# A change to a kernel

A Trainium2 kernel in raw Bass. Each change is traced through the code before it is run; then its result is given, and at the end why.

## The inputs

From the reference program:

~~~python
D_MODEL = 1024
BATCH = 1
SEQ = 1024
DEPTH = 1
HEAD_DIM = 64
ATT_GROUPS = ((128, 1), (512, 4), (2048, 16))
HEADS_PER_GROUP = 4
N_ATT_HEADS = HEADS_PER_GROUP * len(ATT_GROUPS)
ATT_WIDTH = N_ATT_HEADS * HEAD_DIM
ATT_MERGED = HEADS_PER_GROUP * HEAD_DIM
BLK = 128
POOL_WINDOWS = (2, 4, 8, 16)
POOL_GROUP_WIDTH = 3 * D_MODEL // 16
POOL_WIDTH = POOL_GROUP_WIDTH * len(POOL_WINDOWS)
D_FF = 4 * D_MODEL
N_IN = 3 * ATT_WIDTH + POOL_WIDTH + 2 * D_MODEL
NORM_EPS = 1e-6
ALIBI_MAX_BIAS = 8.0
GRID_W = 64
N_ATT_HEADS_2 = 8
ATT_HEAD_DIM = 64
D_ATT = N_ATT_HEADS_2 * ATT_HEAD_DIM
WIN_H_MAX = 8
WIN_W = 16
Q_BLOCK_W = 16
KV_BLOCK_W = Q_BLOCK_W + WIN_W
N_COL_BLOCKS = GRID_W // Q_BLOCK_W
D_REC = D_MODEL
N_REC_BLOCKS = 16
REC_BLOCK = D_REC // N_REC_BLOCKS
CONV_W = 4
LRU_C = 8.0
N_DIR = 2
D_FF_2 = 4 * D_MODEL
EPS = 1e-6
D_IN = 3 * D_ATT + 2 * D_REC + 2 * D_MODEL
SPLITS = [int(v) for v in np.cumsum([D_ATT, D_ATT, D_ATT, D_REC, D_REC, D_MODEL])]
def setup_inputs(seed=0):
    out = dict(first_inputs(seed))
    for name, value in second_inputs(seed + 1).items():
        if name != "x":
            out[name + "_2"] = value
    return out
def setup_inputs(seed=0):
    import zlib
    import numpy as np
    out = dict(_drawn_inputs(seed))
    spreads = {}
    factors = {'norm_mix_g': 4.162, 'norm_mlp_g': 3.072, 'rpb_2': 64.0, 'b_rg_a_2': 8.0, 'b_rg_i_2': 8.0}
    for name, (base, spread) in spreads.items():
        noise = np.random.default_rng([zlib.crc32(name.encode()), seed]).standard_normal(out[name].shape)
        drawn = base * np.exp(spread * noise) if base else spread * noise
        out[name] = __import__('jax').numpy.asarray(drawn.astype(out[name].dtype))
    for name, factor in factors.items():
        out[name] = (out[name] * factor).astype(out[name].dtype)
    return out
~~~

## The kernel

This version passes the check below. Parts that the changes do not touch are left out, as marked.

~~~python
from contextlib import ExitStack
import numpy as np
import concourse.bass as bass
from concourse import mybir
F32 = mybir.dt.float32
FR = mybir.dt.float32r
ALU = mybir.AluOpType
ACT = mybir.ActivationFunctionType
AXX = mybir.AxisListType.X
P = 128
S = 1024
D = 1024
KT = D // P
HC = 512
EPS = 1e-6
KB = 1024
N_PAIR1 = 6
DIL = (1, 4, 16)
SLOPE = [2.0 ** (-8.0 * (h + 1) / 12) for h in range(12)]
PW = 96
WINDOWS = (2, 4, 8, 16)
REC_ORDER = (0, 1, 6, 2, 3, 4, 5, 7)
N_PAIR2 = 4
COL_START = (0, 8, 24, 32)
NEG = -1e30
BIG = 1e30
UNITS_PER_PAIR = 16
VEC = {}
_n = 0
for _name, _w in (("g_mix", 8), ("g_mlp", 8), ("g_fin", 8), ("g_ln1", 8), ("g_ln2", 8), ("g_lnf", 8),
                  ("b_in", 44), ("conv_w", 32), ("conv_b", 8), ("b_rg", 32), ("lam", 16), ("p_scale", 8)):
    VEC[_name] = _n
    _n += _w
NVEC = _n
AHEAD = 4
EXTRA = 4
U_ATT1, U_POOL, U_MRG1, U_OUT, U_MLP = 3 * N_PAIR1 + EXTRA, 8, 32, 8, 64
U_ATT2, U_GAT0, U_GATT, U_REC, U_MRG2 = 3 * N_PAIR2 + EXTRA + 1, 3, 6, 25, 15
SPREADS = (1, 2, 4, 5, 6)
class Stage:
    def __init__(self, u, t, a, d):
        self.u, self.t, self.a, self.d = u, t, a, d
STAGES = {}
_u = _t = _a = _d = 0
for _name, _nu, _na, _nd in (
        ("att1", U_ATT1, U_ATT1, 0), ("pool", U_POOL, 0, 12), ("mrg1", U_MRG1, 0, 32), ("out1", U_OUT, 0, 8),
        ("mlp1", U_MLP, 0, 96), ("att2", U_ATT2, U_ATT2, 0), ("gat0", U_GAT0, 0, 5), ("gatt", U_GATT, 3, 3),
        ("rec", U_REC, 49, 0), ("mrg2", U_MRG2, 7, 8), ("out2", U_OUT, 0, 8), ("mlp2", U_MLP, 0, 96)):
    STAGES[_name] = Stage(_u, _t, _a, _d)
    _u, _t, _a, _d = _u + _nu, _t + _na + _nd, _a + _na, _d + _nd
N_UNITS = _u
def build(nc, xT, wstream, vecs, consts, mask2, bias2, outT, x2):
    ctx = ExitStack()
    with ctx:
        base = (nc.sbuf_base + 31) // 32 * 32
        A0 = base
        B0 = A0 + 64 * KB
        G0 = B0 + 64 * KB
        Z0 = G0 + 32 * KB
        T0 = Z0 + 8 * KB + 64
        W0 = T0 + 16 * KB + 64
        C0 = W0 + 24 * KB
        def at(name, shape, off, dt=F32):
            return nc.alloc_sbuf_tensor_at(name, shape, dt, offset=off)
        a_hi = at("a_hi", [P, KT, S], A0, FR)
        a_lo = at("a_lo", [P, KT, S], A0 + 32 * KB, FR)
        b_hi = at("b_hi", [P, KT, S], B0, FR)
        b_lo = at("b_lo", [P, KT, S], B0 + 32 * KB, FR)
        res = at("res", [P, KT, S], G0)
        zt = at("zt", [P, 2, S], Z0)
        w_raw = at("w_raw", [P, 2, S], W0)
        w_hi = at("w_hi", [P, 2, S], W0 + 8 * KB, FR)
        w_lo = at("w_lo", [P, 2, S], W0 + 16 * KB, FR)
        sq = at("sq", [P, 2, S], T0)
        sqsum = at("sqsum", [P, S], T0 + 8 * KB)
        diag = at("diag", [P, KT, P], T0 + 12 * KB)
        sqsum_g = at("sqsum_g", [P, S], Z0)
        sq_g = at("sq_g", [P, S], Z0 + 4 * KB)
        diag_r = at("diag_r", [P, KT, P], T0)
        og = at("og", [P, N_PAIR1, S], B0)
        qkv1 = at("qkv1", [P, 2, 3, S], B0 + 24 * KB)
        vtok1 = at("vtok1", [P, 2, 8, P], B0 + 48 * KB)
        sm1 = at("sm1", [P, 3, 256], T0)
        pt1 = at("pt1", [P, 2, 256], T0 + 3 * KB)
        mrow = at("mrow", [4, 3, S], B0 + 24 * KB)
        lrow = at("lrow", [4, 3, S], B0 + 36 * KB)
        mmin = at("mmin", [4, S], B0 + 48 * KB)
        den = at("den", [4, S], B0 + 52 * KB)
        mg = at("mg", [P, 2, S], B0 + 56 * KB)
        mgt = at("mgt", [P, 2, HC], B0 + 48 * KB)
        att1_hi = at("att1_hi", [P, 2, S], T0, FR)
        att1_lo = at("att1_lo", [P, 2, S], T0 + 8 * KB, FR)
        PADL = 8
        SP_ = S + PADL
        win = at("win", [P, 2, SP_], Z0)
        att2_hi = at("att2_hi", [P, 4, S], B0, FR)
        att2_lo = at("att2_lo", [P, 4, S], B0 + 16 * KB, FR)
        qk2 = at("qk2", [P, 2, 2, S], B0 + 32 * KB)
        v2 = at("v2", [P, 4, HC], B0 + 48 * KB)
        o2 = at("o2", [P, 2, S], B0 + 56 * KB)
        vtok2 = at("vtok2", [P, 2, 16, P], G0)
        tg01 = at("tg01", [P, 2, S], B0 + 48 * KB)
        tg23 = at("tg23", [P, 2, S], B0 + 32 * KB)
        braw = at("braw", [P, 6, HC], G0 + 16 * KB)
        msk = at("msk", [P, 6, 384], T0)
        bm = at("bm", [P, 4, 384], T0 + 9 * KB + 512)
        sm2 = at("sm2", [P, 3, 384], Z0)
        pt2 = at("pt2", [P, 2, 384], Z0 + 4 * KB + 512)
        rec = at("rec", [P, KT, S], B0)
        R0 = B0 + 32 * KB
        uh = at("uh", [P, S], R0, FR)
        ul = at("ul", [P, S], R0 + 4 * KB, FR)
        th = at("th", [P, 4, S], R0 + 8 * KB)
        uc = at("uc", [P, 2, S], R0 + 24 * KB)
        URW = S + 8
        y_in = at("y_in", [P, 2, S], Z0)
        tm = at("tm", [P, 2, S], T0 + 4 * URW)
        gt = at("gt", [P, S], T0 + 4 * URW + 8 * KB)
        r_hi = at("r_hi", [P, KT, S], R0, FR)
        r_lo = at("r_lo", [P, KT, S], B0, FR)
        off = [C0]
        def const(name, shape):
            n = 4 * int(np.prod(shape[1:]))
            h = at(name, shape, off[0])
            off[0] += (n + 31) // 32 * 32
            return h
        vec = const("vec", [P, NVEC])
        cst = const("cst", [P, 128 + 256 + 128 + 256 + 64])
        ident, dist0, dist2 = cst[:, 0:128], cst[:, 128:384], cst[:, 384:512]
        sel = cst[0:4, 512:768].rearrange("p (a m) -> p a m", a=2)
        invc = cst[:, 768:832].rearrange("p (g t) -> p g t", g=4)
        ones = const("ones", [P, 128])
        mhalf = const("mhalf", [P, 8])
        tick = const("tick", [P, 1])
        warm = const("warm", [P, 1])
        first16 = const("first16", [P, 16])
        gate_b = const("gate_b", [P, 1])
        negm = const("negm", [P, 96])
        lsum = const("lsum", [P, 96])
        rl = const("rl", [P, 96])
# ... lines 141 to 151 left out
        ps = [ctx.enter_context(nc.psum_tensor(f"ps{i}", [P, 2, HC], F32)) for i in range(2)]
        pa = ctx.enter_context(nc.psum_tensor("pa", [P, 4, HC], F32))
        def pair(t):
            return ps[t % 2]
        def pair_flat(t, n=P):
            return ps[t % 2][0:n].rearrange("p c n -> p (c n)")
        def normed(k):
            return (zt[:, 0], zt[:, 1], sq[:, 1], sqsum[:])[k % 4]
        def group_out(g, o):
            out = pa[0:PW, 2 * o:2 * o + 2] if g % 2 else ps[(STAGES["pool"].t + 4 + o) % 2][0:PW]
            return out.rearrange("p c n -> p (c n)")
        sems = {}
        def sem(name):
            if name not in sems:
                sems[name] = ctx.enter_context(nc.semaphore(name))
            return sems[name]
# ... lines 168 to 170 left out
        def V(name, i=0, n=1):
            return vec[:, VEC[name] + i:VEC[name] + i + n]
        block = ctx.enter_context(nc.Block())
        def load_unit(sp, u, slot, first=False):
            if not first:
                sp.wait_ge(s_wlo, u - 1)
            sp.dma_start(w_raw[:, slot:slot + 1], wstream[:, bass.ds(u, 1)]).then_inc(s_w[slot], 16)
        def split_hi(act, u, slot, half_u, t_free):
            act.wait_ge(s_w[slot], 16 * (half_u + 1))
            if t_free is not None:
                act.wait_ge(s_mm, t_free)
            nc.scalar.activation(w_hi[:, slot], w_raw[:, slot], ACT.Copy).then_inc(s_whi, 1)
        def split_lo(dve, u, slot, t_free):
            dve.wait_ge(s_whi, u + 1)
            if t_free is not None:
                dve.wait_ge(s_mm, t_free)
            nc.vector.tensor_tensor(w_lo[:, slot], w_raw[:, slot], w_hi[:, slot].bitcast(F32),
                                    ALU.subtract).then_inc(s_wlo, 1)
        def product(slot, out, xh, xl, k, first, last, kk=None, m=P, wofs=None, kp=P):
            kk = k if kk is None else kk
            wofs = kk * P if wofs is None else wofs
            mm = None
            for n, (w, x) in enumerate(((w_hi, xh), (w_hi, xl), (w_lo, xh))):
                for c in range(2):
                    mm = nc.tensor.matmul(out[0:m, c], w[0:kp, slot, wofs:wofs + m],
                                          x[0:kp, k, c * HC:(c + 1) * HC],
                                          start=first and n == 0, stop=last and n == 2)
            return mm
        def unit8(pe, u, slot, t, xh, xl, m=P, kp=P, nk=KT):
            pe.wait_ge(s_wlo, u + 1)
            mm = None
            for k in range(nk):
                mm = product(slot, pair(t), xh, xl, k, k == 0, k == nk - 1, m=m, kp=kp)
            mm.then_inc(s_mm, 1)
        @block.sync
        def _(sp):
            sp.dma_start(vec[:], vecs).then_inc(sem("s_vec"), 16)
            load_unit(sp, 0, 0, True)
            for k in range(KT):
                sp.dma_start(res[:, k], xT[k * P:(k + 1) * P]).then_inc(sem(f"s_x{k}"), 16)
            sp.dma_start(cst[:], consts).then_inc(sem("s_cst"), 16)
            load_unit(sp, 1, 1, True)
            def units(u0, u1):
                with sp.Fori(u0 // 2, u1 // 2) as i:
                    for slot in range(2):
                        load_unit(sp, 2 * i + slot, slot)
            def out_stage(b, src):
                st = STAGES[f"out{b}"]
                for n in range(KT):
                    if n >= 2:
                        sp.wait_ge(s_outD, st.d + n - 1)
                    else:
                        sp.wait_ge(sem(f"s_msplit{b}"), KT)
                    sp.dma_start(zt[:, n % 2], src[n * P:(n + 1) * P]).then_inc(sem(f"s_xr{b}{n % 2}"), 16)
                    load_unit(sp, st.u + n + 2, n % 2)
# ... lines 226 to 241 left out
        def tile_of(idx):
            return idx // 8, idx // 4 % 2, idx // 8 * 4 + idx % 4
        def has_prev(g, i):
            return (g == 0 and i > 0) or (g == 1 and i % 2 == 1)
        def stat(x, b, j):
            p, idx = divmod(j, UNITS_PER_PAIR)
            _, hh, i = tile_of(idx)
            c = 32 * (p // 2) + 4 * i + 2 * (p % 2) + hh if b == 1 else j
            return x[:, c:c + 1]
        def width(b, j):
            p, idx = divmod(j, UNITS_PER_PAIR)
            if b == 2:
                return 384
            return 256 if has_prev(p // 2, tile_of(idx)[2]) else 128
        VB = {1: 2, 2: 4}
        NP_ = {1: N_PAIR1, 2: N_PAIR2}
        V_STEP = 9
        FILL = 9
        def unit_at(b, t):
            for m in range(AHEAD, 3 * NP_[b] + EXTRA):
                if (48 * (m + 1 - AHEAD) - 1) // FILL == t:
                    return m
            return None
# ... lines 265 to 269 left out
            def norm_power(i, out=rstd, mean=ms):
                pool.wait_ge(sem("s_ms"), i + 1)
                nc.gpsimd.tensor_tensor(out[:], mean[:], mhalf[:], ALU.pow).then_inc(sem("s_rstd"), 1)
            def norm_lo():
                for k in range(1, KT, 2):
                    pool.wait_ge(sem("s_nh"), k + 1)
                    nc.gpsimd.tensor_tensor(a_lo[:, k], normed(k), a_hi[:, k].bitcast(F32),
                                            ALU.subtract).then_inc(sem("s_nlo"), 1)
# ... lines 278 to 344 left out
            def u_lo(c):
                pool.wait_ge(sem("s_uh"), c + 1)
                if c:
                    pool.wait_ge(s_mm, STAGES["rec"].t + 6 * c + 1)
                nc.gpsimd.tensor_tensor(ul[:], uc[:, c % 2], uh[:].bitcast(F32), ALU.subtract).then_inc(sem("s_ul"), 1)
# ... lines 350 to 360 left out
        def _(act):
            def square(n, k):
                if k == 0:
                    if n:
                        act.wait_ge(sem("s_stat"), n)
                elif k >= 3:
                    act.wait_ge(sem("s_sqs"), 7 * n + k - 2)
                nc.scalar.activation(sqsum[:] if k == 0 else sq[:, k % 2], res[:, k], ACT.Square
                                     ).then_inc(sem("s_sq"), 1)
            def copy_rb(n):
                act.wait_ge(sem("s_bc"), SPREADS[n])
                nc.scalar.activation(rb[:], pa[:, 2:4].rearrange("p c n -> p (c n)"), ACT.Copy
                                     ).then_inc(sem("s_rb"), 1)
            def norm_hi():
                for k in range(KT):
                    act.wait_ge(sem("s_nd"), k + 1)
                    nc.scalar.activation(a_hi[:, k], normed(k), ACT.Copy).then_inc(sem("s_nh"), 1)
            def attention(b):
# ... lines 379 to 437 left out
                def v_out(n):
                    p, bt = divmod(n, VB[b])
                    act.wait_ge(s_vt, n + 1)
                    if p >= 2:
                        act.wait_ge(s_pv, UNITS_PER_PAIR * (p - 1))
                    nc.scalar.activation(vtok[:, p % 2, 4 * bt:4 * bt + 4].rearrange("p a c -> p (a c)"),
                                         pa[:, 2], ACT.Copy).then_inc(s_vev, 1)
                def exp(j):
                    w = width(b, j)
                    act.wait_ge(s_max, j + 1)
                    nc.scalar.activation(sm[:, j % 3, 0:w], sm[:, j % 3, 0:w], ACT.Exp, bias=stat(negm, b, j),
                                         accum_out=stat(lsum, b, j)).then_inc(s_exp, 1)
                def probs_out(j):
                    w = width(b, j)
                    act.wait_ge(s_T, j + 1)
                    if j >= 2:
                        act.wait_ge(s_pv, j - 1)
                    nc.scalar.activation(pt[:, j % 2, 0:w], pa[:, 2, 0:w], ACT.Copy).then_inc(s_pt, 1)
                def o_out(c):
                    p, q = divmod(c, 4)
                    chunk, hh = divmod(q, 2)
                    act.wait_ge(s_pv, 4 * (c + 1))
                    rows = slice(64 * hh, 64 * hh + 64)
                    src = pa[rows, 3]
                    if b == 1:
                        dil = DIL[p // 2]
# ... lines 464 to 468 left out
                        else:
                            dst = dst[:, chunk * HC:(chunk + 1) * HC]
                        nc.scalar.activation(dst, src, ACT.Copy).then_inc(s_oev, 1)
                        return
                    if p >= 2:
                        act.wait_ge(sem("s_a2lo"), p - 1)
                    dst = o2[rows, p % 2, chunk * HC:(chunk + 1) * HC].rearrange("p (r n a) -> p n r a", n=4, a=16)
                    nc.scalar.activation(dst, src.rearrange("p (n r a) -> p n r a", n=4, a=16), ACT.Copy
                                         ).then_inc(s_oev, 1)
                def load_bias(p):
                    if p:
                        act.wait_ge(sem("s_bm"), UNITS_PER_PAIR * p)
                    act.dma_start(braw[:], bias2[p]).then_inc(sem("s_braw"), 16)
# ... lines 482 to 510 left out
            def a2_hi(p):
                act.wait_ge(sem("s_oev2"), 4 * (p + 1))
                nc.scalar.activation(att2_hi[:, p], o2[:, p % 2], ACT.Copy).then_inc(sem("s_a2hi"), 1)
# ... lines 514 to 530 left out
            def row_out(n):
                st_, g = divmod(n, 3)
                act.wait_ge(sem("s_row"), n + 1)
                src = pa[0:4, 2 * (n % 2):2 * (n % 2) + 2].rearrange("p c n -> p (c n)")
                dst = (mrow if st_ == 0 else lrow)[:, g]
                dil = DIL[g]
                if dil > 1:
                    dst = dst.rearrange("p (l z) -> p z l", z=dil)
                    src = src.rearrange("p (z l) -> p z l", z=dil)
                nc.scalar.activation(dst, src, ACT.Copy).then_inc(sem("s_rowc"), 1)
            def z_out(z):
                u, t = st.u + z - 4, st.t + z - 4
                split_hi(act, u + 2, u % 2, (u + 2) // 2, t + 1)
            def pool_hi(z):
                act.wait_ge(sem("s_pooled"), z + 1)
                nc.scalar.activation(b_hi[0:PW, z], res[0:PW, z], ACT.Copy).then_inc(sem("s_plhi"), 1)
            def mixed_hi(g):
                t = st.t + 4 + 2 * g
                split_hi(act, st.u + 6 + g, (st.u + g) % 2, (st.u + 6 + g) // 2, t + 2)
                act.wait_ge(s_mm, t + 2)
                for o in range(2):
                    nc.scalar.activation(b_hi[0:PW, 2 * g + o], group_out(g, o), ACT.Copy,
                                         scale=vec[0:PW, VEC["p_scale"] + 2 * g + o:VEC["p_scale"] + 2 * g + o + 1]
                                         ).then_inc(sem("s_pmhi"), 1)
# ... lines 555 to 601 left out
                def hidden(u, t, d, h0, slot):
                    for j in range(4):
                        act.wait_ge(s_w[j % 2], 8 * (u + j + 2 - j % 2) + 16)
                        act.wait_ge(s_mm, t + j + 1)
                        nc.scalar.activation(w_hi[:, j % 2], w_raw[:, j % 2], ACT.Copy).then_inc(s_whi, 1)
                        act.wait_ge(s_outD, d + j + 1)
                        nc.scalar.activation(zt[:, j % 2], zt[:, j % 2], ACT.Square).then_inc(s_sqr, 1)
                        act.wait_ge(s_sqr, h0 + j + 1)
                        nc.scalar.activation(a_hi[:, 4 * slot + j], zt[:, j % 2], ACT.Copy).then_inc(s_hhi, 1)
                def down(u, t):
                    for j in range(4):
                        act.wait_ge(s_w[j % 2], 8 * (u + j + 2 - j % 2) + 16)
                        act.wait_ge(s_mm, t + 2 * j + 2)
                        nc.scalar.activation(w_hi[:, j % 2], w_raw[:, j % 2], ACT.Copy).then_inc(s_whi, 1)
# ... lines 616 to 661 left out
            def u_out(c, u, t):
                act.wait_ge(s_mm, t + 1)
                act.wait_ge(sem("s_urpad"), 2)
                if c >= 2:
                    act.wait_ge(sem("s_conv"), c - 1)
                nc.scalar.activation(ur[c % 2][:, 2:2 + S], pair_flat(t), ACT.Identity, bias=V("b_in", 12 + c)
                                     ).then_inc(s_outA, 1)
                split_hi(act, u + 2, u % 2, (u + 2) // 2, t + 1)
            def y_out(c, u, t):
                split_hi(act, u + 2, u % 2, (u + 2) // 2, t + 1)
                act.wait_ge(s_mm, t + 1)
                if c >= 2:
                    act.wait_ge(sem("s_rec"), c - 1)
                nc.scalar.activation(y_in[:, c % 2], pair_flat(t), ACT.Identity, bias=V("b_in", 20 + c)
                                     ).then_inc(s_outA, 1)
            def u_split(c):
                act.wait_ge(sem("s_conv"), c + 1)
                if c:
                    act.wait_ge(s_mm, gate_t(c - 1) + 4)
                nc.scalar.activation(uh[:], uc[:, c % 2], ACT.Copy).then_inc(sem("s_uh"), 1)
            def gate_t(c):
                return st.t + 3 + 6 * c
# ... lines 684 to 725 left out
            def rec_hi(n, k):
                act.wait_ge(sem("s_rec"), KT if n >= 3 else KT - 1)
                nc.scalar.activation(r_hi[:, k], rec[:, k], ACT.Copy).then_inc(sem("s_rhi"), 1)
# ... lines 729 to 752 left out
        def _(dve):
            def add_square(n, k):
                if k == 0:
                    return
                dve.wait_ge(sem("s_sq"), KT * n + k + 1)
                if k > 1:
                    dve.wait_ge(sem("s_sqs"), 7 * n + k - 1)
                nc.vector.tensor_tensor(sqsum[:], sqsum[:], sq[:, k % 2], ALU.add).then_inc(sem("s_sqs"), 1)
            def spread_diag(out, r):
                nc.vector.tensor_tensor(out[:], ident.unsqueeze(1).broadcast_to([P, KT, P]),
                                        r[:].unsqueeze(2).broadcast_to([P, KT, P]), ALU.mult
                                        ).then_inc(sem("s_diag"), 1)
            def rms(n):
                i = SPREADS[n] - 1
                dve.wait_ge(sem("s_stat"), n + 1)
                nc.vector.tensor_scalar(ms[:], pa[:, 0, 0:8], 1.0 / D, EPS, ALU.mult, ALU.add).then_inc(sem("s_ms"), 1)
                dve.wait_ge(sem("s_rstd"), i + 1)
                spread_diag(diag, rstd)
            def scale_tiles(n, gain, inplace=None):
                dve.wait_ge(sem("s_bc"), SPREADS[n] - (n == 2))
                bc = pa[:, 2:4].rearrange("p c n -> p (c n)")
                def lo(k):
                    dve.wait_ge(sem("s_nh"), k + 1)
                    nc.vector.tensor_tensor(a_lo[:, k], normed(k), a_hi[:, k].bitcast(F32),
                                            ALU.subtract).then_inc(sem("s_nle"), 1)
# ... lines 778 to 786 left out
            def two_norms():
                dve.wait_ge(sem("s_stat"), 3)
                link(nc.vector.tensor_scalar(ms[:], pa[:, 0, 0:8], 1.0 / D, EPS, ALU.mult, ALU.add))
                dve.wait_ge(sem("s_statg"), 1)
                link(nc.vector.tensor_scalar(msg[:], pa[:, 1, 0:8], 1.0 / D, None, ALU.mult))
                nc.vector.scalar_tensor_tensor(out=msg[:], in0=ms[:], scalar=EPS, in1=msg[:],
                                               op0=ALU.mult, op1=ALU.add).then_inc(sem("s_ms"), 2)
# ... lines 794 to 798 left out
                dve.wait_ge(sem("s_bc"), SPREADS[2])
                bc = pa[:, 0:2].rearrange("p c n -> p (c n)")
                for k in range(KT):
                    nc.vector.scalar_tensor_tensor(out=res[:, k], in0=res[:, k], scalar=V("g_fin", k), in1=bc,
                                                   op0=ALU.mult, op1=ALU.mult).then_inc(sem("s_nrm1"), 1)
            def pooled(z):
                dve.wait_ge(sem("s_wsum"), z + 1)
                g = z // 2
                src, zz = win[0:PW, g % 2], res[0:PW, z]
                link(nc.vector.tensor_tensor(first16[0:PW], src[:, PADL:PADL + 16], invc[0:PW, g], ALU.mult))
                link(nc.vector.tensor_tensor(zz[:, 0:16], first16[0:PW], zz[:, 0:16], ALU.subtract))
                nc.vector.scalar_tensor_tensor(out=zz[:, 16:], in0=src[:, PADL + 16:], scalar=1.0 / WINDOWS[g],
                                               in1=zz[:, 16:], op0=ALU.mult, op1=ALU.subtract
                                               ).then_inc(sem("s_pooled"), 1)
            POOL_STEPS = {t: unit_at(1, t) - 3 * N_PAIR1 for t in range(N_PAIR1 * UNITS_PER_PAIR)
                          if (unit_at(1, t) or 0) >= 3 * N_PAIR1}
            def attention(b):
                st = STAGES[f"att{b}"]
                sm = sm1 if b == 1 else sm2
                s_S, s_add, s_max, s_exp, s_rl, s_pn, s_T, s_oev = [sem(f"s_{x}{b}") for x in (
                    "S", "add", "max", "exp", "rl", "pn", "T", "oev")]
                npair = NP_[b]
                nt = npair * UNITS_PER_PAIR
                def add_max(j):
                    p, idx = divmod(j, UNITS_PER_PAIR)
                    _, hh, i = tile_of(idx)
                    w = width(b, j)
                    dve.wait_ge(s_S, j + 1)
                    if j >= 3:
                        dve.wait_ge(s_T, j - 2)
                    sc = pa[:, j % 2, 0:w]
                    if b == 1:
                        g = p // 2
                        dist = dist2 if g == 2 else dist0[:, 256 - w:256]
                        nc.vector.scalar_tensor_tensor(out=sm[:, j % 3, 0:w], in0=dist,
                                                       scalar=-SLOPE[2 * p + hh] * DIL[g], in1=sc,
                                                       op0=ALU.mult, op1=ALU.add).then_inc(s_add, 1)
                    else:
                        dve.wait_ge(sem("s_bm"), j + 1)
                        nc.vector.tensor_tensor(sm[:, j % 3, 0:w], bm[:, j % 4], sc, ALU.add).then_inc(s_add, 1)
                    dve.wait_ge(s_add, j + 1)
                    nc.vector.tensor_reduce(stat(negm, b, j), sm[:, j % 3, 0:w], axis=AXX, op=ALU.max,
                                            negate=True).then_inc(s_max, 1)
                def normalise(j):
                    w = width(b, j)
                    dve.wait_ge(s_exp, j + 1)
                    nc.vector.reciprocal(rl[:, j:j + 1], stat(lsum, b, j)).then_inc(s_rl, 1)
                    dve.wait_ge(s_rl, j + 1)
                    nc.vector.tensor_scalar(sm[:, j % 3, 0:w], sm[:, j % 3, 0:w], rl[:, j:j + 1], None,
                                            ALU.mult).then_inc(s_pn, 1)
                def weights(m):
                    split_lo(dve, st.u + m + 2, (st.u + m) % 2, st.t + m + 1)
                for m in range(AHEAD):
                    weights(m)
                    if b == 1 and m == 0:
                        rms(0)
                        softplus()
                for t in range(nt + 1):
                    p, idx = divmod(t, UNITS_PER_PAIR)
                    if t < nt:
                        add_max(t)
                    if t >= 1:
                        normalise(t - 1)
                    if unit_at(b, t) is not None:
                        weights(unit_at(b, t))
                    if b == 1 and t - 6 in POOL_STEPS:
                        pooled(POOL_STEPS[t - 6])
                    if b == 2 and t >= 19 and (t - 19) % 16 == 0:
                        a2_lo((t - 19) // 16)
                if b == 2:
                    weights(3 * npair + EXTRA)
                    a2_lo(npair - 1)
            def a2_lo(p):
                dve.wait_ge(sem("s_a2hi"), p + 1)
                nc.vector.tensor_tensor(att2_lo[:, p], o2[:, p % 2], att2_hi[:, p].bitcast(F32),
                                        ALU.subtract).then_inc(sem("s_a2lo"), 1)
            chain = sem("s_chain")
            nch = [0]
            def link(ins):
                nch[0] += 1
                ins.then_inc(chain, 1)
                dve.wait_ge(chain, nch[0])
            def softplus():
                dve.wait_ge(sem("s_vec"), 16)
                dve.wait_ge(sem("s_cl"), 2)
                link(nc.vector.tensor_tensor(gg[:], V("g_fin", 0, 8), V("g_ln1", 0, 8), ALU.mult))
                link(nc.vector.tensor_scalar(cl[:, 2], cl[:, 1], 2.0, None, ALU.add))
                link(nc.vector.reciprocal(cl[:, 3], cl[:, 2]))
                link(nc.vector.tensor_tensor(cl[:, 1], cl[:, 1], cl[:, 3], ALU.mult))
                link(nc.vector.tensor_tensor(cl[:, 2], cl[:, 1], cl[:, 1], ALU.mult))
                link(nc.vector.memset(cl[:, 3], 1.0 / 17))
                for i in range(7, -1, -1):
                    link(nc.vector.tensor_tensor(cl[:, 3], cl[:, 3], cl[:, 2], ALU.mult))
                    link(nc.vector.tensor_scalar(cl[:, 3], cl[:, 3], 1.0 / (2 * i + 1), None, ALU.add))
                link(nc.vector.tensor_tensor(cl[:, 3], cl[:, 3], cl[:, 1], ALU.mult))
                link(nc.vector.tensor_scalar(cl[:, 0], V("lam", 0, 16), -1.0, 0.0, ALU.mult, ALU.max))
                link(nc.vector.scalar_tensor_tensor(out=cl[:, 0], in0=cl[:, 3], scalar=2.0, in1=cl[:, 0],
                                                    op0=ALU.mult, op1=ALU.add))
                link(nc.vector.tensor_scalar(cl[:, 4], cl[:, 0], -2.0, None, ALU.mult))
                nc.vector.tensor_scalar(cl[:, 5], cl[:, 0], -4.0, None, ALU.mult).then_inc(sem("s_cldone"), 1)
            for k in range(KT):
                dve.wait_ge(sem("s_xh"), k + 1)
                nc.vector.scalar_tensor_tensor(out=a_lo[:, k], in0=res[:, k], scalar=V("g_mix", k),
                                               in1=a_hi[:, k].bitcast(F32), op0=ALU.mult, op1=ALU.subtract
                                               ).then_inc(sem("s_xl"), 1)
                if k == 0:
                    split_lo(dve, 0, 0, None)
            split_lo(dve, 1, 1, None)
            attention(1)
            st = STAGES["pool"]
            def z_in(z):
                i = z - 4
                split_lo(dve, st.u + i + 2, (st.u + i) % 2, st.t + i + 1)
                dve.wait_ge(s_mm, st.t + i + 1)
                nc.vector.tensor_tensor(res[0:PW, z], pair_flat(st.t + i, PW), rb[0:PW], ALU.mult).then_inc(s_outD, 1)
            z_in(4)
            dve.wait_ge(sem("s_rowc"), 3)
            link(nc.vector.tensor_tensor(mmin[:], mrow[:, 0], mrow[:, 1], ALU.min))
            link(nc.vector.tensor_tensor(mmin[:], mmin[:], mrow[:, 2], ALU.min))
            for g in range(3):
                nc.vector.tensor_tensor(mrow[:, g], mrow[:, g], mmin[:], ALU.subtract).then_inc(sem("s_rowd"), 1)
            st = STAGES["pool"]
            def weights(i):
                split_lo(dve, st.u + i + 2, (st.u + i) % 2, st.t + 4 + 2 * (i - 3))
            pooled(3)
            dve.wait_ge(sem("s_rowe"), 1)
            dve.wait_ge(sem("s_rowc"), 6)
            link(nc.vector.tensor_tensor(lrow[:], lrow[:], mrow[:], ALU.mult))
            link(nc.vector.tensor_tensor(den[:], lrow[:, 0], lrow[:, 1], ALU.add))
            link(nc.vector.tensor_tensor(den[:], den[:], lrow[:, 2], ALU.add))
            link(nc.vector.reciprocal(mmin[:], den[:]))
            z_in(5)
            for g in range(3):
                nc.vector.tensor_tensor(lrow[:, g], lrow[:, g], mmin[:], ALU.mult).then_inc(sem("s_wts"), 1)
            pooled(4)
            z_in(6)
            nb = 0
            for a in range(2):
                for c in range(2):
                    cs = slice(c * HC, (c + 1) * HC)
                    for g in range(3):
                        dve.wait_ge(sem("s_bcm"), nb + 1)
                        bc = pa[:, nb % 4]
                        dst = mg[:, a, cs] if g == 0 else mgt[:, g - 1]
                        nb += 1
                        nc.vector.tensor_tensor(dst, og[:, 2 * g + a, cs], bc, ALU.mult).then_inc(sem("s_bcu"), 1)
                        if nb == 6:
                            pooled(5)
                        if nb == 12:
                            pooled(6)
                        dve.wait_ge(sem("s_bcu"), nb)
                        if g:
                            ins = nc.vector.tensor_tensor(mg[:, a, cs], mg[:, a, cs], mgt[:, g - 1], ALU.add)
                            if g == 2:
                                ins.then_inc(sem("s_mgd"), 1)
                                dve.wait_ge(sem("s_mgd"), 2 * a + c + 1)
# ... lines 955 to 961 left out
            def pool_lo(z):
                dve.wait_ge(sem("s_plhi"), z + 1)
                nc.vector.tensor_tensor(b_lo[0:PW, z], res[0:PW, z], b_hi[0:PW, z].bitcast(F32),
                                        ALU.subtract).then_inc(sem("s_pllo"), 1)
            def mixed_lo(g):
                t = st.t + 4 + 2 * g
                weights(4 + g)
                for o in range(2):
                    dve.wait_ge(sem("s_pmhi"), 2 * g + o + 1)
                    nc.vector.scalar_tensor_tensor(
                        out=b_lo[0:PW, 2 * g + o], in0=group_out(g, o),
                        scalar=vec[0:PW, VEC["p_scale"] + 2 * g + o:VEC["p_scale"] + 2 * g + o + 1],
                        in1=b_hi[0:PW, 2 * g + o].bitcast(F32), op0=ALU.mult, op1=ALU.subtract).then_inc(s_outD, 1)
# ... lines 975 to 1023 left out
                def hidden(u, t, tp, h0, slot):
                    for j in range(4):
                        split_lo(dve, u + j + 2, j % 2, t + j + 1)
                        dve.wait_ge(s_mm, t + j + 1)
                        nc.vector.scalar_tensor_tensor(out=zt[:, j % 2], in0=pair_flat(tp + j), scalar=0.0, in1=rb[:],
                                                       op0=ALU.max, op1=ALU.mult
                                                       ).then_inc(s_outD, 1)
                        dve.wait_ge(s_hhi, h0 + j + 1)
                        nc.vector.tensor_tensor(a_lo[:, 4 * slot + j], zt[:, j % 2], a_hi[:, 4 * slot + j].bitcast(F32),
                                                ALU.subtract).then_inc(s_hlo, 1)
# ... lines 1034 to 1113 left out
            def guards(c):
                dve.wait_ge(sem("s_gsq"), c + 1)
                nc.vector.tensor_scalar(gt[:], gt[:], 0.044715, 1.0, ALU.mult, ALU.add).then_inc(sem("s_gpoly"), 1)
                for d in range(2):
                    dve.wait_ge(sem("s_thr"), 3 * c + d + 1)
                    nc.vector.tensor_scalar(tm[:, d], tm[:, d], -1.0, 0.0, ALU.mult, ALU.max).then_inc(sem("s_neg"), 1)
            def gelu(c):
                dve.wait_ge(sem("s_thr"), 3 * c + 3)
                nc.vector.scalar_tensor_tensor(out=gt[:], in0=gt[:], scalar=1.0, in1=y_in[:, c % 2],
                                               op0=ALU.add, op1=ALU.mult).then_inc(sem("s_gelu"), 1)
            def output(c):
                dve.wait_ge(sem("s_dirs"), c + 1)
                dve.wait_ge(sem("s_gelu"), c + 1)
                nc.vector.scalar_tensor_tensor(out=rec[:, c], in0=gt[:], scalar=0.5, in1=tm[:, 0],
                                               op0=ALU.mult, op1=ALU.mult).then_inc(sem("s_rec"), 1)
            def unit_y(c):
                split_lo(dve, st.u + 3 + 3 * c, (st.u + 1 + 3 * c) % 2, st.t + 2 + 6 * c)
            def unit_u(c):
                split_lo(dve, st.u + 1 + 3 * c, (st.u - 1 + 3 * c) % 2, st.t + 3 + 6 * (c - 1))
            def unit_gates(c):
                split_lo(dve, st.u + 5 + 3 * c, (st.u + 1 + 3 * c) % 2, st.t + 7 + 6 * c)
# ... lines 1135 to 1157 left out
            def rec_lo(n, k):
                dve.wait_ge(sem("s_rhi"), n + 1)
                nc.vector.tensor_tensor(r_lo[:, k], rec[:, k], r_hi[:, k].bitcast(F32), ALU.subtract
                                        ).then_inc(sem("s_rlo"), 1)
            def gated(t1, n, z):
                dve.wait_ge(s_outA, st.a + n)
                dve.wait_ge(s_mm, t1)
                nc.vector.scalar_tensor_tensor(out=zt[:, z], in0=zt[:, z], scalar=1.0,
                                               in1=pa[:, 2 * z:2 * z + 2].rearrange("p c n -> p (c n)"),
                                               op0=ALU.add, op1=ALU.mult).then_inc(sem("s_gz"), 1)
                dve.wait_ge(sem("s_gz"), n + 1)
                r = res[:, bass.ds(n, 1)].rearrange("p a b -> p (a b)")
                nc.vector.tensor_tensor(r, r, zt[:, z], ALU.add).then_inc(s_outD, 1)
# ... lines 1171 to 1187 left out
            scale_tiles(4, V("g_lnf", 0, 8), "s_nrm2")
        @block.tensor
        def _(pe):
            def stats(n):
# ... lines 1192 to 1195 left out
                for i in range(8):
                    mm = nc.tensor.matmul(pa[:, 0, i:i + 1], sqsum[:, i * P:(i + 1) * P], ones[:, 0:1],
                                          start=True, stop=True)
                mm.then_inc(sem("s_stat"), 1)
                if n == 2:
                    pe.wait_ge(sem("s_sqgs"), 7)
                    for i in range(8):
                        mm = nc.tensor.matmul(pa[:, 1, i:i + 1], sqsum_g[:, i * P:(i + 1) * P], ones[:, 0:1],
                                              start=True, stop=True)
                    mm.then_inc(sem("s_statg"), 1)
            def broadcast(i, src=diag, bank=2):
                pe.wait_ge(sem("s_diag"), i + 1)
                for c in range(2):
                    mm = nc.tensor.matmul(pa[:, bank + c], ones[:],
                                          src[:, 4 * c:4 * c + 4].rearrange("p a n -> p (a n)"),
                                          start=True, stop=True)
                mm.then_inc(sem("s_bc"), 1)
            def enter(name):
                st = STAGES[name]
                if st.a:
                    pe.wait_ge(s_outA, st.a)
                if st.d:
                    pe.wait_ge(s_outD, st.d)
                return st
            def attention(b):
# ... lines 1221 to 1229 left out
                def fill(m0, m1):
                    for i in range(m0, m1):
# ... lines 1232 to 1244 left out
                        w, x = ((w_hi, a_hi), (w_hi, a_lo), (w_lo, a_hi))[n]
                        mm = nc.tensor.matmul(pair(t)[:, c], w[:, u % 2, k * P:(k + 1) * P],
                                              x[:, k, c * HC:(c + 1) * HC], start=(k == 0 and n == 0),
                                              stop=(k == KT - 1 and n == 2))
                        if r == 5 and k == KT - 1:
                            mm.then_inc(s_mm, 1)
                def v_batch(n):
# ... lines 1252 to 1255 left out
                    for a in range(4):
                        if b == 1:
                            src = qkv1[:, p % 2, 0, (4 * bt + a) * P:(4 * bt + a + 1) * P]
                        else:
                            src = v2[:, bt, a * P:(a + 1) * P]
                        mm = nc.tensor.transpose(pa[:, 2, a * P:(a + 1) * P], src, ident)
                    mm.then_inc(s_vt, 1)
                    batches[0] = n + 1
                def scores(j):
# ... lines 1265 to 1276 left out
                    if b == 1:
                        lhsT = q[:, i * P:(i + 1) * P]
                        rhs = k[:, (i + 1) * P - w:(i + 1) * P]
                        out = pa[:, j % 2, 0:w]
                    else:
                        hf, n = divmod(i, 4)
                        lhsT = q[:, n * 256 + hf * 128:n * 256 + hf * 128 + 128]
                        c0 = COL_START[n]
                        rhs = k.rearrange("p (r c) -> p r c", c=64)[:, 4 * hf:4 * hf + 12, c0:c0 + 32]
                        out = pa[:, j % 2, 0:w].rearrange("p (r c) -> p r c", c=32)
                    nc.tensor.matmul(out, lhsT, rhs, start=True, stop=True).then_inc(s_S, 1)
                def transpose_probs(j):
                    w = width(b, j)
                    pe.wait_ge(s_pn, j + 1)
                    if j:
                        pe.wait_ge(s_pt, j)
                    pe.wait_ge(s_vev, batches[0])
                    for a in range(w // P):
                        mm = nc.tensor.transpose(pa[:, 2, a * P:(a + 1) * P], sm[:, j % 3, a * P:(a + 1) * P], ident)
                    mm.then_inc(s_T, 1)
                def values(j):
                    p, idx = divmod(j, UNITS_PER_PAIR)
                    _, hh, i = tile_of(idx)
                    nb = width(b, j) // P
                    pe.wait_ge(s_pt, j + 1)
                    if idx == 0:
                        pe.wait_ge(s_vev, VB[b] * (p + 1))
                    if idx % 4 == 0 and j >= 8:
                        pe.wait_ge(s_oev, j // 4 - 1)
                    for a in range(nb):
                        if b == 1:
                            blk = i - nb + 1 + a
                        else:
                            hf, n = divmod(i, 4)
                            blk = 4 * n + hf + a
                        mm = nc.tensor.matmul(pa[64 * hh:64 * hh + 64, 3, (i % 4) * P:(i % 4 + 1) * P],
                                              vtok[:, p % 2, blk, 64 * hh:64 * hh + 64],
                                              pt[:, j % 2, a * P:(a + 1) * P], start=(a == 0), stop=(a == nb - 1))
                    mm.then_inc(s_pv, 1)
                fill(0, 48)
                if b == 1:
                    stats(0)
                    fill(48, 78)
                    broadcast(0)
                    fill(78, 48 * 3)
                    pe.wait_ge(sem("s_rb"), 1)
                else:
                    fill(48, 48 * 3)
                    pe.wait_ge(sem("s_nd"), KT)
                for n in range(VB[b]):
                    v_batch(n)
                    fill(48 * 3 + 48 // VB[b] * n, 48 * 3 + 48 // VB[b] * (n + 1))
                for t in range(nt + 2):
                    p, idx = divmod(t, UNITS_PER_PAIR)
                    if t < nt:
                        scores(t)
                    if p + 1 < npair and V_STEP <= idx < V_STEP + VB[b]:
                        if t >= 2:
                            pe.wait_ge(s_pt, t - 1)
                        v_batch(VB[b] * (p + 1) + idx - V_STEP)
                    if t < nt:
                        fill(48 * AHEAD + FILL * t, 48 * AHEAD + FILL * (t + 1))
                    else:
                        fill(48 * AHEAD + FILL * nt + 24 * (t - nt), 48 * AHEAD + FILL * nt + 24 * (t - nt + 1))
                    if 1 <= t <= nt:
                        transpose_probs(t - 1)
                    if t >= 2:
                        values(t - 2)
            attention(1)
            pe.wait_ge(sem("s_oev1"), 4 * N_PAIR1)
            st = STAGES["pool"]
            def rows(n):
                st_, g = divmod(n, 3)
                if n >= 2:
                    pe.wait_ge(sem("s_rowc"), n - 1)
                src = negm if st_ == 0 else lsum
                for i in range(8):
                    mm = nc.tensor.matmul(pa[0:4, 2 * (n % 2) + i // 4, (i % 4) * P:(i % 4 + 1) * P],
                                          src[:, 32 * g + 4 * i:32 * g + 4 * i + 4], ident, start=True, stop=True)
                mm.then_inc(sem("s_row"), 1)
            def channels(z):
                i = z - 4
                if i >= 2:
                    pe.wait_ge(s_outD, st.d + i - 1)
                else:
                    pe.wait_ge(s_outA, st.a + i - 1)
                pe.wait_ge(s_wlo, st.u + i + 1)
                for k in range(KT):
                    mm = product((st.u + i) % 2, pair(st.t + i), a_hi, a_lo, k, k == 0, k == KT - 1, m=PW, wofs=k * P)
                    if k == KT - 1:
                        mm.then_inc(s_mm, 1)
                    if z == 7:
                        spread(4 + k)
            def spread(nb):
                a, r = divmod(nb, 6)
                c, g = divmod(r, 3)
                pe.wait_ge(sem("s_wts"), 3)
                if nb >= 4:
                    pe.wait_ge(sem("s_bcu"), nb - 3)
                nc.tensor.matmul(pa[:, nb % 4], sel[:, a], lrow[:, g, c * HC:(c + 1) * HC],
                                 start=True, stop=True).then_inc(sem("s_bcm"), 1)
            for n in range(6):
                rows(n)
            channels(5)
            channels(6)
            for nb in range(4):
                spread(nb)
            channels(7)
            for g in range(4):
                u, t = st.u + 4 + g, st.t + 4 + 2 * g
                pe.wait_ge(s_wlo, u + 1)
                for o in range(2):
                    if g >= 2:
                        pe.wait_ge(s_outD, st.d + 4 + 2 * (g - 2) + o + 1)
                    elif g == 0:
                        pe.wait_ge(s_outD, st.d + 3 + o)
                    out = pa[:, 2 * o:2 * o + 2] if g % 2 else pair(t + o)
                    for k in range(2):
                        pe.wait_ge(sem("s_pllo"), 2 * g + k + 1)
                        mm = product(u % 2, out, b_hi, b_lo, 2 * g + k, k == 0, k == 1, m=PW, kp=PW,
                                     wofs=(2 * k + o) * PW)
                    mm.then_inc(s_mm, 1)
            st = enter("mrg1")
            with pe.Fori(0, KT) as n:
# ... lines 1401 to 1406 left out
            def out_stage(b):
                st = enter(f"out{b}")
                for m in range(KT):
                    if m >= 2:
                        pe.wait_ge(s_outD, st.d + m - 1)
                    pe.wait_ge(s_wlo, st.u + m + 1)
                    for k in range(KT):
                        if m == 0:
                            pe.wait_ge(sem(f"s_msplit{b}"), k + 1)
                        mm = product(m % 2, pair(m), a_hi, a_lo, k, k == 0, k == KT - 1)
                    mm.then_inc(s_mm, 1)
            out_stage(1)
            def mlp(b):
# ... lines 1420 to 1437 left out
                def down(u, d, h, slot):
                    pe.wait_ge(s_hlo, h)
                    for j in range(4):
                        pe.wait_ge(s_wlo, u + j + 1)
                        for o in range(2):
                            m = 2 * j + o
                            pe.wait_ge(s_outD, d + m - 1)
                            for k in range(4):
                                mm = product(j % 2, pair(m), a_hi, a_lo, 4 * slot + k, k == 0, k == 3,
                                             wofs=(2 * k + o) * P)
                            mm.then_inc(s_mm, 1)
                hidden(st.u, st.d, True)
                with pe.Fori(0, 3) as i:
                    for e in range(2):
# ... lines 1452 to 1482 left out
            def proj(c_out, u, t):
                if t - st.t >= 2:
                    pe.wait_ge(s_outA, st.a + t - st.t - 1)
                unit8(pe, u, u % 2, t, a_hi, a_lo)
            def gates(c, u, t):
                pe.wait_ge(s_wlo, u + 1)
                pe.wait_ge(sem("s_ul"), c + 1)
                for o in range(4):
                    pe.wait_ge(s_outA, st.a + t + o - st.t - 1)
                    mm = product(u % 2, pair(t + o), uh3, ul3, 0, True, True, wofs=o * P)
                    mm.then_inc(s_mm, 1)
            uh3 = uh[:].unsqueeze(1)
# ... lines 1495 to 1503 left out
            def projected(u, slot, n, o):
                pe.wait_ge(s_outD, st.d + n - 1)
                pe.wait_ge(s_wlo, u + 1)
                for k in range(KT):
                    mm = product(slot, pa[:, 2 * o:2 * o + 2], r_hi, r_lo, k, k == 0, k == KT - 1)
                mm.then_inc(s_mm, 1)
            with pe.Fori(0, KT // 2 - 1) as i:
# ... lines 1511 to 1522 left out
def tiles(w, n, width=P, rows=P):
    k = w.shape[0] // rows
    return w.reshape(k, rows, w.shape[1])[:, :, n * width:(n + 1) * width].transpose(1, 0, 2)
# ... lines 1526 to 1596 left out
    def hidden(g, u):
        for j in range(4):
            out[:, u + j] = tiles(w1, 4 * g + j)
        return u + 4
    def down(g, u):
        for j in range(4):
            out[:, u + j] = tiles(w2[4 * g * P:4 * (g + 1) * P], j, 2 * P).reshape(P, KT, P)
        return u + 4
# ... lines 1605 to 1610 left out
def columns(v):
    return v.reshape(-1, P).T
def packed_vectors(i):
    out = np.zeros((P, NVEC), np.float32)
    def put(name, a):
        out[0:a.shape[0], VEC[name]:VEC[name] + a.shape[1]] = a
# ... lines 1617 to 1653 left out
def relative_bias(rpb):
    h = rpb.shape[0]
    pad = np.zeros((h, 15 + 8, 31 + 32), np.float32)
    pad[:, 4:19, 16:47] = rpb
    out = np.zeros((h // 2, 8, 16, 3, 2, 16, 32), np.float32)
    for r in range(8):
        for a in range(16):
            for o, s in enumerate((0, -8, -16)):
                c0 = s - a + 31
                out[:, r, a, o] = pad[:, 7 - r:23 - r, c0:c0 + 32].reshape(h // 2, 2, 16, 32)
    return out.reshape(h // 2, P, 6, HC)
def kernel(**inputs):
    import concourse.bacc as bacc
# ... lines 1667 to 1677 left out
    args = [nc.dram_tensor(n, a.shape, F32, kind="ExternalInput").ap() for n, a in arrays.items()]
    args.append(nc.dram_tensor("outT", (D, S), F32, kind="ExternalOutput").ap())
    args.append(nc.dram_tensor("x2", (D, S), F32, kind="Internal").ap())
# ... lines 1681 to 1684 left out
~~~

## The check

Each version is built for the chip and then run in the instruction-level simulator with its race detector on. The run must end, and the outputs must be finite and agree with the reference within bounds. A version can fail by a data race, a semaphore race, a deadlock, NaN or inf, wrong values, a read of memory that it has not written, or a refusal by the build. The simulator fills memory that was never written with NaN and refuses most reads of bytes that still belong to an earlier tile.

## Change 1, to the kernel above

~~~diff
--- before.py
+++ after.py
@@ -82,6 +82,10 @@
         vtok1 = at("vtok1", [P, 2, 8, P], B0 + 48 * KB)
         sm1 = at("sm1", [P, 3, 256], T0)
         pt1 = at("pt1", [P, 2, 256], T0 + 3 * KB)
+        wz = at("wz", [P, 2, HC], B0 + 24 * KB, FR)
+        xz = at("xz", [P, 2, HC], B0 + 28 * KB, FR)
+        wb = at("wb", [P, 2, HC], B0 + 32 * KB, mybir.dt.bfloat16)
+        xb = at("xb", [P, 2, HC], B0 + 34 * KB, mybir.dt.bfloat16)
         mrow = at("mrow", [4, 3, S], B0 + 24 * KB)
         lrow = at("lrow", [4, 3, S], B0 + 36 * KB)
         mmin = at("mmin", [4, S], B0 + 48 * KB)
@@ -896,6 +900,8 @@
                                                     op0=ALU.mult, op1=ALU.add))
                 link(nc.vector.tensor_scalar(cl[:, 4], cl[:, 0], -2.0, None, ALU.mult))
                 nc.vector.tensor_scalar(cl[:, 5], cl[:, 0], -4.0, None, ALU.mult).then_inc(sem("s_cldone"), 1)
+            for tile in (wz[:].bitcast(F32), xz[:].bitcast(F32), wb[:], xb[:]):
+                nc.vector.memset(tile, 0.0).then_inc(sem("s_zero"), 1)
             for k in range(KT):
                 dve.wait_ge(sem("s_xh"), k + 1)
                 nc.vector.scalar_tensor_tensor(out=a_lo[:, k], in0=res[:, k], scalar=V("g_mix", k),
@@ -1342,6 +1348,28 @@
                         transpose_probs(t - 1)
                     if t >= 2:
                         values(t - 2)
+            def warm_up():
+                pe.wait_ge(sem("s_zero"), 4)
+                for i in range(10):
+                    nc.tensor.matmul(pa[:, i % 2], wz[:, 0, 0:P], xz[:, i % 2], start=i < 2, stop=i >= 8)
+                for i in range(8):
+                    nc.tensor.matmul(pa[:, 2], wz[:, i % 2, 0:P], xz[:, 0], start=i == 0, stop=i == 7)
+                for i in range(8):
+                    nc.tensor.matmul(pa[:, i % 2], wz[:, 0, 0:P], xz[:, i % 2], start=True, stop=True)
+                for i in range(10):
+                    nc.tensor.matmul(pa[:, i % 2, 0:256], wz[:, 0, 0:P], xz[:, i % 2, 0:256], start=True, stop=True)
+                for i in range(8):
+                    nc.tensor.matmul(pa[:, i % 2], wz[0:64, 0, 0:P], xz[0:64, i % 2], start=True, stop=True)
+                for i in range(8):
+                    nc.tensor.matmul(pa[:, i % 2], wz[0:64, 0, 0:P] if i % 2 else wz[64:128, 0, 0:P],
+                                     xz[0:64, i % 2] if i % 2 else xz[64:128, i % 2], start=True, stop=True)
+                for i in range(10):
+                    nc.tensor.matmul(pa[:, i % 2], wb[:, 0, 0:P], xb[:, i % 2], start=True, stop=True)
+                for i in range(8):
+                    nc.tensor.matmul(pa[0:96, i % 2], wz[:, 0, 0:96], xz[:, i % 2], start=True, stop=True)
+                for i in range(8):
+                    nc.tensor.matmul(pa[:, i % 2, 0:384], wz[:, 0, 0:P], xz[:, i % 2, 0:384], start=True, stop=True)
+            warm_up()
             attention(1)
             pe.wait_ge(sem("s_oev1"), 4 * N_PAIR1)
             st = STAGES["pool"]
~~~

### Trace

1. The diff, hunk by hunk.
 - Hunk 1: four new SBUF names over region B: `wz` (FR) at B0+24 KB, `xz` (FR) at B0+28 KB, `wb` (bf16) at B0+32 KB, `xb` (bf16) at B0+34 KB, each `[P, 2, HC]`.
 - Hunk 2: four Vector memsets of zero at the head of the Vector program, each adding 1 to a new semaphore `s_zero`.
 - Hunk 3: `warm_up()` on the tensor queue before `attention(1)`: one wait `s_zero >= 4`, then 78 matmuls into `pa` banks 0, 1 and 2, with no increments.

2. Bytes. `wz` takes 2·512·4 = 4096 bytes, B0+24..28 KB, and `xz` takes 28..32 KB. `wb` takes 2·512·2 = 2048 bytes, 32..34 KB, and `xb` takes 34..36 KB. The four do not overlap. They sit inside an already reserved 64 KB region, so no space is added. All starts are multiples of 2 KB from a 32-aligned base, so the element alignment holds.

3. Which live names share B0+24..36 KB? `qkv1` is 2·3·4 KB = 24 KB at B0+24..48 KB. `mrow` is at 24..36 KB. `b_hi` covers 0..32 KB and `b_lo` starts at 32 KB. `att2_hi`, `att2_lo`, `qk2` and `rec` belong to later stages. `og` ends at B0+24 KB exactly (6·4 KB), so the zeros do not touch it. `vtok1` starts at B0+48 KB, clear of them.

4. Can a write of `qkv1` meet a warm-up read? The evacuation in attention is left out. Its data comes from `pair(t)`, filled by `fill`, whose printed tail is `if r == 5 and k == KT - 1: mm.then_inc(s_mm, 1)`. The first such increment follows `fill(0, 48)` on the tensor queue, behind all 78 warm-up matmuls. The Trainium skill says that matmuls start and complete in program order and that an increment attached to a matmul fires on its completion. Any reader of a finished unit waits on `s_mm`, so a `qkv1` write follows every read of `wz`, `xz`, `wb` and `xb`. The exact wait in the evacuation is unseen, but a product cannot be correctly evacuated in the passing kernel without it.

5. Can a `qkv1` write meet the memsets? The chain is memset, `s_zero`, `pe.wait_ge(sem("s_zero"), 4)`, warm-up, first unit, `s_mm`, evacuation. It is ordered through to the write. `mrow` is written even later, after `s_row`.

6. What else is active early? Sync loads `vec`, `w_raw`, `res` and `cst`, at C0, W0 and G0. Scalar squares go to `sqsum` and `sq` at T0, and the first split goes to `a_hi`. Vector then writes `a_lo` and `w_lo`. None is in B0+24..36 KB. GpSimd's opening lines are partly left out; the printed names it would serve (such as `mhalf`, `ones`) are constants. No printed early access reaches the region.

7. The semaphore. `for tile in (...)` makes exactly four trips, each `.then_inc(sem("s_zero"), 1)`, on one engine. The only wait asks for the full total of 4. It cannot be met by three, and nothing clears or reuses the name. No partial value is used, so the completion order of the memsets is irrelevant. `sem(name)` creates one semaphore, whichever block asks first.

8. Can the wait hang? The memsets come before `dve.wait_ge(sem("s_xh"), k + 1)` and wait on nothing. Vector does not need the tensor queue to reach them. The previous first operation of the tensor queue was the fill, so the wait adds only delay; no one waits on a tensor result to make the zeros.

9. Are the memsets legal and do they cover the reads? The FR tiles are written through `bitcast(F32)`, of equal size, and bf16 is written directly. All are SBUF outputs, so the PSUM dtype rule does not enter. All 128 partitions and both 512-wide halves are written. Reads go up to `xz[:, 1]`, `xb[:, 1]` and `wz[:, 1, 0:P]`, all written. bf16 zero is a proper zero, so no NaN is read. The products are all 0.

10. Does writing FR data as F32 draw a build refusal? Passing code writes `w_hi`, `a_hi` and `w_lo` under the FR dtype and bitcasts only on reads, so this is a new form. Zero is the same bits in both. The Trainium skill does not say that a producer must carry the float32r dtype. This remains a risk, not a finding.

11. Matmul shapes. Group 1, i=0..9: `pa[:, i % 2]`, start at i=0,1 and stop at i=8,9, giving one five-matmul group per bank. Group 2: bank 2, start at 0 and stop at 7. The rest use start and stop on each. Outputs are 512, 256 and 384 fp32 wide, each within one 2 KiB bank. The `wb`/`xb` group has bf16 on both operands; all others have FR on both. The 96-column case writes `pa[0:96, i % 2]`, with stationary 96 wide.

12. Row halves. For i odd both operands use 0:64; for i even both use 64:128. The conditional expressions match: `wz[0:64...] if i % 2 else wz[64:128...]` and the same for `xz`. The start partitions 0 and 64 are legal tile rows.

13. Do two row tiles write one bank at once? The skill warns that this raises a collision. In the alternating group, rows 64:128 go always to bank 0 and rows 0:64 always to bank 1, so neighbours use different banks. At the entrance, the preceding K=64 group ends with i=6 (rows 0:64, bank 0) and i=7 (rows 0:64, bank 1); then rows 64:128 go to bank 0. Between the two bank-0 writes stands i=7, a full 512-column matmul on the same rows as i=6. It can stream only behind i=6, and the next starts no earlier than it. This leaves a possible overlap of the drain of i=6, which in-order start and completion does not strictly exclude. After the alternating group, the bf16 matmuls use all rows, so they share rows with both predecessors. The entrance is the one weak PSUM point.

14. Do other engines touch `pa` during warm-up? Their first printed use is `ms` from `pa[:, 0, 0:8]`, after `s_stat`. That increment is attached to a matmul behind the warm-up. `copy_rb` waits for `s_bc`, also behind. Thus no two-engine bank conflict arises.

15. Do leftover zeros or written-bits change results? `stats` uses `start=True` on each column, `broadcast` uses `start=True`, and scores and transposes restart too. Values start with `a == 0` in bank 3, which warm-up never touches. `ps` is untouched. The groups all closed, so no pending accumulation stays.

16. Names. `tile` is a local loop name; `tile_of` and `tiles` are distinct. `wz`, `xz`, `wb`, `xb` are bound in `build` before the blocks. `warm` stays a separate constant from `warm_up`.

17. Weighing. No certain fault was found. The riskiest access is the zeroed region shared with `qkv1`; it is closed by `mm.then_inc(s_mm, 1)` behind the warm-up on an in-order tensor queue. Remaining risks are a build check on F32-written float32r operands (step 10) and the row-tile handover in bank 0 (step 13). The forecast is a pass.

Verdict before the run: it passes the check (chance of passing: 83 in 100).

### Result

The version failed with a data race.

~~~text
PsumBankConflict: PSUM bank conflict (core 0): PE WRITE(pa) and the earlier PE WRITE(pa) both use PSUM bank 4, partitions 0-31, and nothing orders them: the earlier instruction is PE instruction #43 and engine PE is only synchronized with PE instructions through #0. PSUM collision: two Tensor Engine matmuls from different row tiles (stationary operands at SBUF partitions 0 and 64, tiling mode 64x128) write the same PSUM bank quadrant (partitions 0-127 and 0-127) without ordering. The PE array runs different row tiles of one tiling mode concurrently; on trn2 this is NRT error 1004 (PSUM_COLLISION) at 4 or more fp32 columns per matmul and silently wrong sums at 1-2 columns.
Prior Instruction I-6874 :  PE Matmult out=[dt.float32@pa_set:[[2048, 128], [1, 512]]] in=[dt.float32r@xz_70_set:[[1024, 64], [1, 512]], dt.float32r@wz_69_set:[[1024, 64], [1, 128]]] start_tensor_calc=True stop_tensor_calc=True tile_size=(64, 128) tile_position=(0, 0) 
Current Instruction I-6876 :  PE Matmult out=[dt.float32@pa_set:[[2048, 128], [1, 512]]] in=[dt.float32r@xz_70_set+65536:[[1024, 64], [1, 512]], dt.float32r@wz_69_set+65536:[[1024, 64], [1, 128]]] start_tensor_calc=True stop_tensor_calc=True tile_size=(64, 128) tile_position=(64, 0) 
~~~

## Trying a fix

Step 13 found it: `pa` bank 0 is the message's PSUM bank 4, I-6874 is i=6 of the K=64 loop at partition 0, and I-6876 is i=0 of the alternating loop at 64. The upper rows need a bank that no 0:64 matmul wrote; bank 2 qualifies.

~~~diff
--- before.py
+++ after.py
@@ -1362,5 +1362,5 @@
                     nc.tensor.matmul(pa[:, i % 2], wz[0:64, 0, 0:P], xz[0:64, i % 2], start=True, stop=True)
                 for i in range(8):
-                    nc.tensor.matmul(pa[:, i % 2], wz[0:64, 0, 0:P] if i % 2 else wz[64:128, 0, 0:P],
+                    nc.tensor.matmul(pa[:, 2 - i % 2], wz[0:64, 0, 0:P] if i % 2 else wz[64:128, 0, 0:P],
                                      xz[0:64, i % 2] if i % 2 else xz[64:128, i % 2], start=True, stop=True)
                 for i in range(10):
~~~

`2 - i % 2` sends rows 64:128 to bank 2 and leaves rows 0:64 in bank 1, so no bank meets both half-row tiles in the warm-up. Bank 2's earlier writers use all 128 rows, like the accepted handover into the K=64 loop. Its next printed writers, the `v_batch` transposes, restart it after the first fills. Counts and space are unchanged. The remaining risk is the float32r memset form or a later fault that the early stop hid. Chance of passing: 87 in 100.

The patched version passed the check.

The pass confirms that moving the upper rows to bank 2 removes the conflict and that the F32 memsets of float32r tiles are accepted; it was not run on a chip. The patch cures the fault by taking away the shared bank and adds no order. It gives up nothing but the bank choice of one loop; all 78 matmuls stay, and no other printed warm-up loop needs mending. One sentence of the try is wrong: the next printed writer of bank 2 is not `v_batch` but `broadcast(0)`, which is called before it and writes `pa[:, bank + c]` with `bank=2`. Its matmuls use all 128 partitions and `start=True`, so the choice of bank 2 still stands.

## Why change 1 failed

The rule is in the Trainium skill's page "PSUM — Partial Sum Buffer": different row tiles must not write one PSUM bank at the same time, and software has to synchronise them. The checker does not take queue order as that. Before the change there was no `warm_up`, so no such pair stood here. Whether this pair overlaps on a chip is unclear: one 512-column matmul lies between the two, and starts and completions are in order.

The trace in hindsight. Step 13 found the exact pair but underrated it. It argued that the matmul between "can stream only behind i=6, and the next starts no earlier than it", conceded that in-order start and completion "does not strictly exclude" an overlap, and called the entrance "the one weak PSUM point". Step 17 then wrote "No certain fault was found" and wrongly called the region shared with `qkv1` the riskiest access; the handover in bank 0 was. The unchecked assumption was that distance on the queue does what a wait must do. The printed loops show `pa[:, i % 2]` in both, rows 0:64 ending one, rows 64:128 opening the next, and no wait or increment in `warm_up` after its first line. That was reason enough to expect a checker failure before the run.

Step 10's doubt about F32 writes into FR tiles brought no refusal: the failing version reached the simulator with those memsets, and the patched version passed with them. Step 15's remark that warm-up never touches bank 3 also holds for the patched version.

To carry over. When matmuls use partial contraction rows, list each one's start partition and PSUM bank across loop boundaries too; different row tiles of one tiling mode in one bank and quadrant need an order between them, such as a wait, or separate banks. The checker did not count queue order here, with one matmul between the two.
